# Two-layer modulated transformer with differential and grouped-query attention, gated feed-forward

A Trainium2 kernel in Tile, and a series of changes to it. Each change is traced through the code, then its result is given.

The kernel keeps 640 tokens as eight transposed `xT` tiles in SBUF and runs two layers of norm, projection, attention, output projection and feed-forward. Operands of the large products are split by ScalarE and VectorE into a rounded part and a remainder, and `prod` sums three TensorE products per pair in PSUM. Attention walks 40 units `(pr, t)`: `scores` makes two probability tiles per unit, a short `queue` delays them, and `mix_values` transposes them and multiplies by `V`, while `mod` and `subln` advance one generator step per unit. Weights stream through `raw`, `whi` and `wlo`. Semaphores are derived from tile accesses, and each tag has a fixed number of slots that its tiles take in the order of their first writes.

## The kernel

This version passes the check below.

~~~python
import math
import numpy as np
import concourse.bacc as bacc
import concourse.bass as bass
import concourse.tile as tile
from concourse import mybir
from concourse.bass_utils import run_bass_kernel_spmd
from concourse.masks import make_identity
F32 = mybir.dt.float32
F32R = mybir.dt.float32r
I32 = mybir.dt.int32
AF = mybir.ActivationFunctionType
ALU = mybir.AluOpType
AX = mybir.AxisListType
PSUM = bass.MemoryType.PSUM
P = 128
D = 1024
KC = D // P
DEPTH = 2
SEQ = 128
DEC = 512
NT = SEQ + DEC
NTILE = NT // P
PAST = 256
HID = 2816
GRID_W = 64
HD = 64
EPS = 1e-6
HALF = NT // 2
NKEY = DEC + SEQ + PAST
CTX0 = DEC
OLD0 = DEC + SEQ
PARTS = (8, 8, 6)
class Net:
    def __init__(self, nc, tc, ins, outs, pools):
        self.nc, self.tc, self.ins, self.outs = nc, tc, ins, outs
        self.sb, self.ps = pools
    def t(self, shape, tag, dt=F32, bufs=1):
        return self.sb.tile(shape, dt, tag=tag, name=tag, bufs=bufs)
    def S(self):
        return self.ps.tile([P, 1024], F32, tag="S", name="S", bufs=3)
    def mm(self):
        return self.ps.tile([P, 512], F32, tag="mm", name="mm", bufs=2)
    def acc2(self):
        s = self.S()
        return s, s[:, 0:HALF], s[:, 512:512 + HALF]
    def split(self, hi, lo, src, bias=None):
        nc = self.nc
        if bias is None:
            nc.scalar.activation(hi, src, AF.Copy)
            nc.vector.tensor_tensor(lo, src, hi.bitcast(F32), ALU.subtract)
        else:
            nc.scalar.activation(hi, src, AF.Identity, bias=bias)
            nc.vector.scalar_tensor_tensor(lo, src, bias, hi.bitcast(F32), ALU.add, ALU.subtract)
    def rsqrt(self, out, src, scale, n):
        v = self.nc.vector
        a = self.t([P, 32], "rs_a", bufs=2)[:, :n]
        b = self.t([P, 32], "rs_b", bufs=2)[:, :n]
        c = self.t([P, 32], "rs_c", bufs=2)[:, :n]
        v.tensor_scalar(a, src, scale, EPS, ALU.mult, ALU.add)
        v.tensor_scalar(b.bitcast(I32), a.bitcast(I32), 1, None, ALU.logical_shift_right)
        v.tensor_scalar(c.bitcast(I32), b.bitcast(I32), -1, 0x5F3759DF, ALU.mult, ALU.add)
        for i in range(3):
            v.scalar_tensor_tensor(b, c, -0.5, a, ALU.mult, ALU.mult)
            v.tensor_tensor(b, b, c, ALU.mult)
            v.scalar_tensor_tensor(out if i == 2 else c, b, 1.5, c, ALU.add, ALU.mult)
    def setup(self):
        nc, ins = self.nc, self.ins
        self.ident = self.t([P, P], "ident")
        make_identity(nc, self.ident)
        self.ones = self.t([P, 1], "ones")
        nc.vector.memset(self.ones, 1.0)
        self.rope = self.t([P, 4, 2 * HD], "rope")
        self.rows = []
        for l in range(DEPTH):
            r = self.t([P, P], "rows", bufs=2)
            nc.vector.memset(r, 0.0)
            nc.sync.dma_start(r[0:48], ins["b_mod"][l].rearrange("(r c) -> r c", c=P))
            nc.sync.dma_start(r[48:56], ins["norm_attn"][l].rearrange("(r c) -> r c", c=P))
            nc.sync.dma_start(r[56:64], ins["norm_ffn"][l].rearrange("(r c) -> r c", c=P))
            nc.sync.dma_start(r[64:65], ins["subln"][l:l + 1])
            if l == 0:
                nc.sync.dma_start(r[72:80], ins["c"].rearrange("o (r c) -> (o r) c", c=P))
                nc.sync.dma_start(r[80:88], ins["c_ctx"].rearrange("(r c) -> r c", c=P))
            self.rows.append(r)
        self.vec, self.modT = [], []
        for l in range(DEPTH):
            pt = self.mm()
            nc.tensor.transpose(pt[:, 0:P], self.rows[l], self.ident)
            v = self.t([P, 96], "vec", bufs=2)
            nc.vector.tensor_copy(v, pt[:, 0:96])
            self.vec.append(v)
            self.modT.append(self.t([P, 48, 2], "modT", bufs=2))
        self.cT = self.t([P, KC, 32], "cT")
        nc.vector.memset(self.cT, 0.0)
        nc.scalar.activation(self.cT[:, :, 0], self.vec[0][:, 72:80], AF.Silu)
        nc.scalar.activation(self.cT[:, :, 1], self.vec[0][:, 80:88], AF.Silu)
    def setup_layers(self):
        nc, ins = self.nc, self.ins
        nc.sync.dma_start(self.rope, ins["rope"].rearrange("(t p) d -> p t d", p=P))
        self.gain, self.nlam = [], []
        for l in range(DEPTH):
            g = self.t([P, 4, HD], "gain", bufs=2)
            for i, n in enumerate(("q_norm_a", "k_norm_a", "q_norm_b", "k_norm_b")):
                nc.sync.dma_start(g[:, i], ins[n][l].partition_broadcast(P))
            lv = self.t([P, 4, HD], "P", bufs=3)
            for i, n in enumerate(("lambda_q1", "lambda_q2", "lambda_k1", "lambda_k2")):
                nc.sync.dma_start(lv[:, i], ins[n][l].partition_broadcast(P))
            for i in (0, 2):
                nc.vector.tensor_scalar(g[:, i], g[:, i], HD ** -0.5, None, ALU.mult)
            self.gain.append(g)
            s = self.t([P, 2], "lams", bufs=1)
            nc.vector.tensor_tensor(lv[:, 0:2], lv[:, 0:2], lv[:, 2:4], ALU.mult)
            nc.vector.tensor_reduce(s, lv[:, 0:2], AX.X, ALU.add)
            nc.scalar.activation(s, s, AF.Exp)
            lam = self.t([P, 1], "lam", bufs=2)
            init = 0.8 - 0.6 * math.exp(-0.3 * l)
            nc.vector.scalar_tensor_tensor(lam, s[:, 0:1], init, s[:, 1:2], ALU.add, ALU.subtract)
            self.nlam.append(lam)
            nc.vector.tensor_scalar(self.vec[l][:, 64:65], self.vec[l][:, 64:65], 1.0 - init, None, ALU.mult)
    def load_x(self):
        nc, ins = self.nc, self.ins
        self.xT = [self.t([P, NT], f"x{k}") for k in range(KC)]
        halves = {}
        for h in range(2):
            for t in range(NTILE):
                xt = self.t([P, 512], f"k{h * NTILE + t}")
                src = ins["x_prompt"][0] if t == 0 else ins["x_sample"][0, (t - 1) * P:t * P]
                nc.sync.dma_start(xt, src[:, h * 512:(h + 1) * 512])
                halves[h, t] = xt
        self.stat_begin()
        for k in range(KC):
            ps = self.S()
            for t in range(NTILE):
                nc.tensor.transpose(ps[:, t * P:(t + 1) * P], halves[k // 4, t][:, (k % 4) * P:(k % 4 + 1) * P],
                                    self.ident)
            nc.vector.tensor_copy(self.xT[k], ps[:, 0:NT])
            self.stat_add(k)
    def mod(self, l, g, wide):
        nc = self.nc
        w = self.ins["w_mod"]
        acc = self.mm()
        for k in range(KC):
            src = w[l, k * P:(k + 1) * P, g * 2048:(g + 1) * 2048]
            if wide and k % 2:
                parts = [self.t([P, 1024], tag, bufs=4) for tag in ("whi", "wlo")]
            else:
                raw = self.t([P, 2048], "raw", bufs=2)
                parts = [raw[:, 0:1024], raw[:, 1024:2048]]
            if wide and k % 2:
                for i in range(2):
                    nc.sync.dma_start(parts[i], src[:, i * 1024:(i + 1) * 1024])
            else:
                nc.sync.dma_start(raw, src)
            for j in range(4):
                nc.tensor.matmul(acc[32 * j:32 * j + 32, :], lhsT=self.cT[:, k, :],
                                 rhs=parts[j // 2][:, (j % 2) * 512:(j % 2 + 1) * 512],
                                 start=(k == 0), stop=(k == KC - 1), tile_position=(0, 32 * j))
            if k < KC - 1:
                yield
        m = self.t([P, 512], "P", bufs=3)
        nc.vector.tensor_copy(m, acc)
        pt = self.mm()
        for i in range(4):
            nc.tensor.transpose(pt[:, i * P:(i + 1) * P], m[:, i * P:(i + 1) * P], self.ident)
        for c in range(2):
            src = pt.rearrange("p (i j c) -> p j i c", i=4, j=4)[:, :, :, c]
            dst = self.modT[l][:, 16 * g:16 * g + 16, c].rearrange("p (j i) -> p j i", i=4)
            bias = self.vec[l][:, 16 * g:16 * g + 16].rearrange("p (j i) -> p j i", i=4)
            nc.vector.tensor_tensor(dst, src, bias, ALU.add)
        yield
    def m(self, l, which, k, c):
        return self.modT[l][:, which * KC + k, c:c + 1]
    def stat_begin(self):
        self.ssq = self.t([P, NT], "PT", bufs=2)
    def stat_add(self, k):
        nc = self.nc
        if k == 0:
            nc.scalar.activation(self.ssq, self.xT[0], AF.Square)
        else:
            sq = self.t([P, NT], "P", bufs=3)
            nc.scalar.activation(sq, self.xT[k], AF.Square)
            nc.vector.tensor_tensor(self.ssq, self.ssq, sq, ALU.add)
    def scale_vec(self, l, which):
        nc = self.nc
        a = self.t([P, KC, 2], "A", bufs=2)
        off = 48 if which == 0 else 56
        mo = 8 if which == 0 else 32
        for c in range(2):
            nc.vector.scalar_tensor_tensor(a[:, :, c], self.modT[l][:, mo:mo + KC, c], 1.0,
                                           self.vec[l][:, off:off + KC], ALU.add, ALU.mult)
        return a
    def norm(self, l, which):
        nc = self.nc
        a = self.scale_vec(l, which)
        sh = 0 if which == 0 else 3
        st = self.mm()
        for t in range(NTILE):
            nc.tensor.matmul(st[:, t:t + 1], lhsT=self.ssq[:, t * P:(t + 1) * P], rhs=self.ones, start=True, stop=True)
        r = self.t([P, NTILE], "rstd", bufs=2)
        self.rsqrt(r, st[:, 0:NTILE], 1.0 / D, NTILE)
        rb = self.S()
        for t in range(NTILE):
            nc.tensor.matmul(rb[:, t * P:(t + 1) * P], lhsT=r[:, t:t + 1].broadcast_to([P, P]), rhs=self.ident,
                             start=True, stop=True)
        hi = [self.t([P, NT], f"hi{k}", F32R) for k in range(KC)]
        lo = [self.t([P, NT], f"lo{k}", F32R) for k in range(KC)]
        segs = ((0, P, 1), (P, HALF, 0), (HALF, NT, 0))
        for s, e, c in segs:
            for k in range(KC):
                tmp = self.t([P, NT], "Q", bufs=6)[:, 0:e - s]
                nc.vector.scalar_tensor_tensor(tmp, self.xT[k][:, s:e], a[:, k, c:c + 1], rb[:, s:e],
                                               ALU.mult, ALU.mult)
                self.split(hi[k][:, s:e], lo[k][:, s:e], tmp, bias=self.m(l, sh, k, c))
        return hi, lo
    def wstream(self):
        ins = self.ins
        specs = []
        def rows(w):
            return lambda c0, n: lambda raw: [(raw[:, :, 0:n], w[:, c0:c0 + n].rearrange("(k p) c -> p k c", p=P))]
        for l in range(DEPTH):
            w = ins["w_in"][l]
            for b in self.blocks:
                c0 = b[1]
                key = ("in", l, c0)
                if b[0] == "qb":
                    r0 = b[2]
                    def load(raw, w=w, r0=r0):
                        out = []
                        for r in range(2):
                            for g in range(2):
                                c = 1536 + g * 256 + (r0 + r) * HD
                                out.append((raw[:, :, (2 * r + g) * HD:(2 * r + g + 1) * HD],
                                            w[:, c:c + HD].rearrange("(k p) c -> p k c", p=P)))
                        return out
                else:
                    load = rows(w)(c0, 256)
                for i in range(2):
                    specs.append((key, KC, load, (slice(4 * i, 4 * i + 4), slice(0, 256)), [4, 256]))
            w = ins["w_out"][l]
            for c0 in range(0, D, 256):
                def load(raw, w=w, c0=c0):
                    out = [(raw[:, 0:4, :], w[0:512, c0:c0 + 256].rearrange("(k p) c -> p k c", p=P))]
                    for g in range(2):
                        out.append((raw[g * 64:(g + 1) * 64, 4:8, :],
                                    w[512 + g * 256:512 + (g + 1) * 256, c0:c0 + 256].rearrange("(r p) c -> p r c", p=HD)))
                    return out
                for i in range(2):
                    specs.append((("out", l, c0), KC, load, (slice(0, KC), slice(i * P, (i + 1) * P)), [KC, P]))
            j0 = 0
            for n in PARTS:
                w = ins["w_gate_up"][l]
                for j in range(j0, j0 + n, 2):
                    for i in range(2):
                        for u in range(2):
                            c0 = u * HID + j * P
                            specs.append((("gu", l, c0), KC, rows(w)(c0, 256),
                                          (slice(0, KC), slice(i * P, (i + 1) * P)), [KC, P]))
                w = ins["w_down"][l][j0 * P:(j0 + n) * P]
                for c0 in range(0, D, 256):
                    for i in range(2):
                        specs.append((("dn", l, j0, c0), n, rows(w)(c0, 256),
                                      (slice(0, n), slice(i * P, (i + 1) * P)), [n, P]))
                j0 += n
        self.specs = specs
        self.raws, self.wt, self.pos, self.prepped, self.loaded = {}, {}, 0, 0, 0
    def w_load(self, upto):
        while self.loaded < min(upto, len(self.specs)):
            key, n, load, sl, shape = self.specs[self.loaded]
            if key not in self.raws:
                raw = self.t([P, 2048], "raw", bufs=2)
                v = raw.rearrange("p (k c) -> p k c", c=256)[:, 0:n]
                for dst, src in load(v):
                    self.nc.sync.dma_start(dst, src)
                self.raws[key] = v
            self.loaded += 1
    def w_prep(self, upto):
        upto = min(upto, len(self.specs))
        while self.prepped < upto:
            i = self.prepped
            self.w_load(i + 1)
            key, n, load, sl, shape = self.specs[i]
            src = self.raws[key][:, sl[0], sl[1]]
            hi = self.t([P, 1024], "whi", F32R, bufs=4).rearrange("p (k c) -> p k c", c=shape[1])[:, 0:shape[0]]
            lo = self.t([P, 1024], "wlo", F32R, bufs=4).rearrange("p (k c) -> p k c", c=shape[1])[:, 0:shape[0]]
            self.split(hi, lo, src)
            self.wt[i] = (hi, lo)
            self.prepped += 1
    def w_next(self, ahead=2):
        i = self.pos
        self.w_prep(i + 1 + ahead)
        self.pos += 1
        return self.wt.pop(i)
    def prod(self, out, pairs):
        n = len(pairs)
        for i, ((lh, ll), (rh, rl)) in enumerate(pairs):
            self.nc.tensor.matmul(out, lhsT=lh, rhs=rh, start=(i == 0), stop=False)
            self.nc.tensor.matmul(out, lhsT=lh, rhs=rl, start=False, stop=False)
            self.nc.tensor.matmul(out, lhsT=ll, rhs=rh, start=False, stop=(i == n - 1))
    blocks = (("ka", 512, 0), ("ka", 768, 2), ("kv", 2048, 4), ("va", 1024, 0), ("va", 1280, 256),
              ("qa", 0, 0), ("qa", 256, 2), ("qb", 1536, 0), ("qb", 1792, 2))
    def project(self, l, h):
        self.load_cache(l)
        post, late = None, []
        for i, block in enumerate(self.blocks):
            done = self.project_block(l, h, block, i == len(self.blocks) - 1)
            if post:
                self.project_post(l, late, *post)
            post = done
        self.project_post(l, late, *post)
        for f in late:
            f()
    def project_block(self, l, h, block, final):
        nc = self.nc
        hi, lo = h
        kind, c0, arg = block
        w = [self.w_next(0 if final else 2), self.w_next(0 if final else 2)]
        dst = []
        if kind in ("qa", "qb"):
            pr0 = arg if kind == "qa" else arg + 4
            dst = [self.t([P, NTILE, P], f"q{pr0 + i}") for i in range(2)]
            self.q.update({pr0 + i: dst[i] for i in range(2)})
        elif kind == "ka":
            dst = [self.t([P, NTILE, P], "Q", bufs=6) for i in range(2)]
        elif kind == "kv":
            dst = [self.t([P, NTILE, P], "Q", bufs=6)]
        nh = 2 * len(dst)
        ss = self.t([P, NTILE * 4], "ss", bufs=2)[:, 0:NTILE * nh] if nh else None
        for t0, nt in ((0, 2), (2, 2), (4, 1)):
            ps = self.S() if nt == 2 else self.mm()
            for i in range(nt):
                tt = (t0 + i) * P
                self.prod(ps[:, i * 512:i * 512 + 256],
                          [((hi[k][:, tt:tt + P], lo[k][:, tt:tt + P]),
                            (w[k // 4][0][:, k % 4], w[k // 4][1][:, k % 4])) for k in range(KC)])
            pv = ps.rearrange("p (t c) -> p t c", c=512)[:, 0:nt]
            if kind == "va":
                nc.scalar.activation(self.V[:, t0:t0 + nt, arg:arg + 256], pv[:, :, 0:256], AF.Copy)
                continue
            for i, d in enumerate(dst):
                nc.scalar.activation(d[:, t0:t0 + nt, :], pv[:, :, i * P:(i + 1) * P], AF.Copy)
            if kind == "kv":
                nc.scalar.activation(self.V[:, t0:t0 + nt, 512:640], pv[:, :, P:2 * P], AF.Copy)
            sq = self.t([P, 2, 256], "P", bufs=3)[:, 0:nt, 0:nh * HD]
            nc.scalar.activation(sq, pv[:, :, 0:nh * HD], AF.Square)
            nc.vector.tensor_reduce(ss.rearrange("p (t h) -> p t h", t=NTILE)[:, t0:t0 + nt],
                                    sq.rearrange("p t (h d) -> p t h d", d=HD), AX.X, ALU.add)
        return kind, arg, dst, ss
    def project_post(self, l, late, kind, arg, dst, ss):
        nc, outs = self.nc, self.outs
        for f in late:
            f()
        late.clear()
        if kind == "va":
            if arg:
                late.append(lambda: nc.sync.dma_start(outs["dv"][0, l].rearrange("s h d -> s (h d)"),
                                                      self.V[:, 0, 0:512]))
            return
        nh = 2 * len(dst)
        r = self.t([P, NTILE * 4], "rq", bufs=2)[:, 0:NTILE * nh]
        self.rsqrt(r, ss, 1.0 / HD, NTILE * nh)
        r = r.rearrange("p (t h) -> p t h", t=NTILE)
        gi = {"qa": 0, "ka": 1, "qb": 2, "kv": 3}[kind]
        for i, d in enumerate(dst):
            self.finish_heads(l, d, r[:, :, 2 * i:2 * i + 2], gi)
            pr = arg + i
            if kind == "ka":
                late.append(lambda d=d, pr=pr: nc.sync.dma_start(
                    outs["dk"][0, l, :, pr].rearrange("s c d -> s (c d)"), d[:, 0]))
            elif kind == "kv":
                late.append(lambda d=d: nc.sync.dma_start(outs["gk"][0, l].rearrange("s h d -> s (h d)"), d[:, 0]))
                late.append(lambda: nc.sync.dma_start(outs["gv"][0, l].rearrange("s h d -> s (h d)"),
                                                      self.V[:, 0, 512:640]))
            if kind in ("ka", "kv"):
                self.stack_keys(l, pr, d)
    def finish_heads(self, l, d, r, gi):
        nc = self.nc
        v = d.rearrange("p t (h e) -> p t h e", e=HD)
        nc.vector.tensor_tensor(v, v, r.unsqueeze(3).broadcast_to([P, NTILE, 2, HD]), ALU.mult)
        f = d.rearrange("p t (h e) -> p (t h) e", e=HD)
        nc.gpsimd.tensor_tensor(f, f, self.gain[l][:, gi:gi + 1].broadcast_to([P, 2 * NTILE, HD]), ALU.mult)
        lat = v[:, 1:NTILE]
        tmp = self.t([P, 4, 2, HD], "PT", bufs=2)
        hh = HD // 2
        cos, sin = self.rope[:, :, 0:HD], self.rope[:, :, HD:2 * HD]
        for a in range(2):
            s = sin[:, :, a * hh:(a + 1) * hh].unsqueeze(2).broadcast_to([P, 4, 2, hh])
            nc.gpsimd.tensor_tensor(tmp[:, :, :, a * hh:(a + 1) * hh], lat[:, :, :, (1 - a) * hh:(2 - a) * hh], s,
                                    ALU.mult)
        nc.vector.tensor_tensor(lat, lat, cos.unsqueeze(2).broadcast_to([P, 4, 2, HD]), ALU.mult)
        nc.vector.tensor_tensor(lat, lat, tmp, ALU.add)
    def load_cache(self, l):
        nc, ins = self.nc, self.ins
        self.q = {}
        self.V = self.t([P, NTILE + 2, 640], "V")
        self.ks, self.ck = {}, {}
        for pr in range(5):
            ck = self.t([P, 2, P], f"q{pr + 3}")
            old = ins["cache_diff_k"][0, l, :, pr] if pr < 4 else ins["cache_gqa_k"][0, l]
            nc.sync.dma_start(ck, old.rearrange("(t p) a d -> p t (a d)", p=P))
            self.ck[pr] = ck
        nc.sync.dma_start(self.V[:, NTILE:, 0:512], ins["cache_diff_v"][0, l].rearrange("(t p) h d -> p t (h d)", p=P))
        nc.sync.dma_start(self.V[:, NTILE:, 512:640], ins["cache_gqa_v"][0, l].rearrange("(t p) h d -> p t (h d)", p=P))
    def stack_keys(self, l, pr, d):
        nc = self.nc
        ka = self.t([P, NKEY], f"k{2 * pr}", F32R)
        kb = self.t([P, NKEY], f"k{2 * pr + 1}", F32R)
        self.ks[pr] = (ka, kb)
        ck = self.ck[pr]
        ps = self.S()
        tiles = [d[:, t] for t in range(1, NTILE)] + [d[:, 0]] + [ck[:, t] for t in range(2)]
        for i, src in enumerate(tiles):
            nc.tensor.transpose(ps[:, i * P:(i + 1) * P], src, self.ident)
        src = ps[:, 0:NKEY]
        nc.scalar.activation(ka[0:64], src[0:64], AF.Copy)
        nc.scalar.activation(kb[64:128], src[64:128], AF.Copy)
        nc.vector.tensor_tensor(ka[64:128], src[0:64], ka[0:64].bitcast(F32), ALU.subtract)
        nc.vector.tensor_tensor(kb[0:64], src[64:128], kb[64:128].bitcast(F32), ALU.subtract)
    def scores(self, Q, j, ks, t):
        nc = self.nc
        Qd, Ql = Q[j], Q[2]
        s = self.S()
        n = P if t == 0 else DEC + PAST
        cols = slice(t * P, (t + 1) * P)
        regs = ((0, P, CTX0),) if t == 0 else ((0, DEC, 0), (DEC, DEC + PAST, OLD0))
        kk = ks[j]
        for a, b, k0 in regs:
            nc.tensor.matmul(s[:, a:b], lhsT=Qd[:, cols], rhs=kk[:, k0:k0 + b - a], start=True, stop=False)
            nc.tensor.matmul(s[:, a:b], lhsT=Ql[64 * j:64 * j + 64, cols], rhs=kk[64 * j:64 * j + 64, k0:k0 + b - a],
                             start=False, stop=True)
        mx = self.t([P, 1], "mx", bufs=8)
        nc.vector.tensor_reduce(mx, s[:, 0:n], AX.X, ALU.max, negate=True)
        p = self.t([P, 1024], "whi", bufs=4)[:, 0:n] if j == 0 else self.t([P, 768], "P", bufs=3)[:, 0:n]
        den = self.t([P, 1], "den", bufs=8)
        nc.scalar.activation(p, s[:, 0:n], AF.Exp, bias=mx, accum_out=den)
        r = self.t([P, 1], "rden", bufs=8)
        nc.vector.reciprocal(r, den)
        return p, r
    def stack_queries(self, pr):
        nc = self.nc
        ps = self.S()
        for t in range(NTILE):
            nc.tensor.transpose(ps[:, t * P:(t + 1) * P], self.q[pr][:, t], self.ident)
        Q = [self.t([P, NT], "Q", F32R, bufs=6) for _ in range(3)]
        src = ps[:, 0:NT]
        for j in range(2):
            half = src[64 * j:64 * j + 64]
            nc.scalar.activation(Q[j][64 * j:64 * j + 64], half, AF.Copy)
            nc.sync.dma_start(Q[j][64 - 64 * j:128 - 64 * j].bitcast(F32), Q[j][64 * j:64 * j + 64].bitcast(F32))
            nc.vector.tensor_tensor(Q[2][64 * j:64 * j + 64], half, Q[j][64 * j:64 * j + 64].bitcast(F32), ALU.subtract)
        return Q
    def weights(self, l, isA, num):
        nc = self.nc
        (p0, r0), (p1, r1) = num
        if isA:
            nc.gpsimd.tensor_scalar(p1, p1, r1, self.nlam[l], ALU.mult, ALU.mult)
            nc.vector.scalar_tensor_tensor(p0, p0, r0, p1, ALU.mult, ALU.subtract)
            return [p0]
        nc.gpsimd.tensor_scalar(p0, p0, r0, 1.0, ALU.mult, ALU.mult)
        nc.gpsimd.tensor_scalar(p1, p1, r1, 1.0, ALU.mult, ALU.mult)
        return [p0, p1]
    def mix_values(self, l, pr, t, num, mix):
        nc = self.nc
        isA = pr < 4
        vi = [0] if t == 0 else list(range(1, NTILE + 2))
        n = len(vi) * P
        pts = []
        for j, p in enumerate(self.weights(l, isA, num)):
            if t or not j:
                ps = self.S()
            c0 = 0 if t else j * P
            for i in range(len(vi)):
                nc.tensor.transpose(ps[:, c0 + i * P:c0 + (i + 1) * P], p[:, i * P:(i + 1) * P], self.ident)
            pt = self.t([P, 1024], "wlo", bufs=4)[:, 0:n]
            if j:
                nc.vector.tensor_copy(pt, ps[:, c0:c0 + n])
            else:
                nc.scalar.activation(pt, ps[:, c0:c0 + n], AF.Copy)
            pts.append(pt)
        if t == 1:
            self.o = self.mm()
        o = self.o[:, (t - 1) * P:t * P] if t else ps[:, 512:512 + P]
        for i, v in enumerate(vi):
            first, last = i == 0, i == len(vi) - 1
            if isA:
                nc.tensor.matmul(o, lhsT=self.V[:, v, pr * P:(pr + 1) * P], rhs=pts[0][:, i * P:(i + 1) * P],
                                 start=first, stop=last)
            else:
                for j in range(2):
                    nc.tensor.matmul(o[64 * j:64 * j + 64], lhsT=self.V[:, v, 512 + 64 * j:576 + 64 * j],
                                     rhs=pts[j][:, i * P:(i + 1) * P], start=first, stop=last,
                                     tile_position=(0, 64 * j))
        if t in (0, 4):
            cols = slice(P, NT) if t else slice(0, P)
            src = self.o if t else o
            if isA:
                nc.vector.tensor_copy(self.q[pr].rearrange("p t c -> p (t c)")[:, cols], src)
            else:
                self.split(mix[0][pr][:, cols], mix[1][pr][:, cols], src)
    def attention(self, l):
        mix = ([self.t([P, NT], f"hi{k}", F32R) for k in range(KC)],
               [self.t([P, NT], f"lo{k}", F32R) for k in range(KC)])
        units = [(pr, t) for pr in range(8) for t in (1, 2, 3, 4, 0)]
        side = [self.mod(l, 1, False), self.mod(l, 2, False)]
        if l + 1 < DEPTH:
            side.append(self.mod(l + 1, 0, False))
        norm = self.subln(l, mix)
        Q = {0: self.stack_queries(0)}
        queue = []
        for u, (pr, t) in enumerate(units):
            ks = self.ks[pr if pr < 4 else 4]
            queue.append((pr, t, [self.scores(Q[pr], j, ks, t) for j in range(2)]))
            if t == 2 and pr < 7:
                Q[pr + 1] = self.stack_queries(pr + 1)
            if len(queue) > 2:
                a, b, num = queue.pop(0)
                self.mix_values(l, a, b, num, mix)
            if u >= 22:
                next(norm, None)
            while side:
                if next(side[0], self) is not self:
                    break
                side.pop(0)
            if not side and u > 32:
                self.w_load(self.pos + 4)
        for a, b, num in queue:
            self.mix_values(l, a, b, num, mix)
        return mix
    def subln(self, l, mix):
        nc = self.nc
        hi, lo = mix
        st = self.S()
        for h in range(4):
            o = self.q[h].rearrange("p t c -> p (t c)")
            sq = self.t([P, NT], "P", bufs=3)
            nc.scalar.activation(sq, o, AF.Square)
            for t in range(NTILE):
                c = h * NTILE + t
                nc.tensor.matmul(st[:, c:c + 1], lhsT=sq[:, t * P:(t + 1) * P], rhs=self.ones, start=True, stop=True)
        r = self.t([P, 4 * NTILE], "rsub", bufs=1)
        self.rsqrt(r, st[:, 0:4 * NTILE], 1.0 / P, 4 * NTILE)
        for h in range(4):
            yield
            o = self.q[h].rearrange("p t c -> p (t c)")
            rb = self.S()
            for t in range(NTILE):
                c = h * NTILE + t
                nc.tensor.matmul(rb[:, t * P:(t + 1) * P], lhsT=r[:, c:c + 1].broadcast_to([P, P]), rhs=self.ident,
                                 start=True, stop=True)
            nc.vector.scalar_tensor_tensor(o, o, self.vec[l][:, 64:65], rb[:, 0:NT], ALU.mult, ALU.mult)
            self.split(hi[h], lo[h], o)
    def residual(self, l, act, which, n, last):
        nc = self.nc
        hi, lo = act
        if last:
            self.stat_begin()
        for mb in range(KC):
            w = self.w_next()
            s, a0, a1 = self.acc2()
            for out, c in ((a0, 0), (a1, HALF)):
                self.prod(out, [((w[0][:, k], w[1][:, k]), (hi[k][:, c:c + HALF], lo[k][:, c:c + HALF]))
                                for k in range(n)])
            x = self.xT[mb]
            for b, e, c, src in ((0, P, 1, a0[:, 0:P]), (P, HALF, 0, a0[:, P:HALF]), (HALF, NT, 0, a1)):
                nc.vector.scalar_tensor_tensor(x[:, b:e], src, self.m(l, which, mb, c), x[:, b:e], ALU.mult, ALU.add)
            if last:
                self.stat_add(mb)
    def ffn(self, l, h):
        nc = self.nc
        hi, lo = h
        for pi, n in enumerate(PARTS):
            ahi = [None] * n
            alo = [None] * n
            for j in range(n):
                wg = self.w_next()
                g, g0, g1 = self.acc2()
                for out, c in ((g0, 0), (g1, HALF)):
                    self.prod(out, [((wg[0][:, k], wg[1][:, k]), (hi[k][:, c:c + HALF], lo[k][:, c:c + HALF]))
                                    for k in range(KC)])
                sg = self.t([P, 2, HALF], "P", bufs=3)
                nc.scalar.activation(sg, g.rearrange("p (t c) -> p t c", c=512)[:, :, 0:HALF], AF.Silu)
                wu = self.w_next()
                u, u0, u1 = self.acc2()
                for out, c in ((u0, 0), (u1, HALF)):
                    self.prod(out, [((wu[0][:, k], wu[1][:, k]), (hi[k][:, c:c + HALF], lo[k][:, c:c + HALF]))
                                    for k in range(KC)])
                nc.vector.tensor_tensor(sg, u.rearrange("p (t c) -> p t c", c=512)[:, :, 0:HALF], sg, ALU.mult)
                ahi[j] = self.t([P, NT], f"k{j}", F32R)
                alo[j] = self.t([P, NT], f"q{j}", F32R)
                self.split(ahi[j], alo[j], sg.rearrange("p t c -> p (t c)"))
            self.residual(l, (ahi, alo), 5, n, pi == len(PARTS) - 1 and l < DEPTH - 1)
    def store(self):
        nc = self.nc
        for k in range(KC):
            ps = self.S()
            for t in range(NTILE):
                nc.tensor.transpose(ps[:, t * P:(t + 1) * P], self.xT[k][:, t * P:(t + 1) * P], self.ident)
            o = self.t([P, NTILE, P], "Q", bufs=6)
            src = ps[:, 0:NT].rearrange("p (t c) -> p t c", c=P)
            if k % 2:
                nc.vector.tensor_copy(o, src)
            else:
                nc.scalar.copy(o, src)
            nc.sync.dma_start(self.outs["yp"][0][:, k * P:(k + 1) * P], o[:, 0])
            nc.sync.dma_start(self.outs["ys"][0][:, k * P:(k + 1) * P].rearrange("(t p) c -> p t c", p=P), o[:, 1:])
    def run(self):
        self.wstream()
        self.setup()
        self.load_x()
        for _ in self.mod(0, 0, True):
            pass
        self.setup_layers()
        for l in range(DEPTH):
            self.w_prep(self.pos + 2)
            self.project(l, self.norm(l, 0))
            mix = self.attention(l)
            self.residual(l, mix, 2, KC, True)
            self.ffn(l, self.norm(l, 1))
        self.store()
_INS = ("x_prompt", "x_sample", "cache_diff_k", "cache_diff_v", "cache_gqa_k", "cache_gqa_v", "c", "c_ctx", "w_mod",
        "b_mod", "norm_attn", "w_in", "q_norm_a", "k_norm_a", "lambda_q1", "lambda_k1", "lambda_q2", "lambda_k2",
        "subln", "q_norm_b", "k_norm_b", "w_out", "norm_ffn", "w_gate_up", "w_down")
_OUTS = (("yp", (1, SEQ, D)), ("ys", (1, DEC, D)), ("dk", (1, DEPTH, SEQ, 4, 2, HD)), ("dv", (1, DEPTH, SEQ, 4, 2 * HD)),
         ("gk", (1, DEPTH, SEQ, 2, HD)), ("gv", (1, DEPTH, SEQ, 2, HD)))
def rope_table():
    t = np.arange(DEC)
    freqs = np.float32(10000.0) ** (-np.arange(0, HD // 2, 2, dtype=np.float32) / np.float32(HD // 2))
    row = (t // GRID_W).astype(np.float32)[:, None] * freqs
    col = (t % GRID_W).astype(np.float32)[:, None] * freqs
    ang = np.concatenate([row, col], axis=-1).astype(np.float32)
    c, s = np.cos(ang), np.sin(ang)
    return np.ascontiguousarray(np.concatenate([c, c, -s, s], axis=-1).astype(np.float32))
def kernel(**inputs):
    nc = bacc.Bacc("TRN2", target_bir_lowering=False, num_devices=1, dynamic_dma_scratch_size=1024)
    arrays, ins, outs = {}, {}, {}
    for name in _INS + ("rope",):
        a = rope_table() if name == "rope" else np.ascontiguousarray(inputs[name])
        arrays["in_" + name] = a
        ins[name] = nc.dram_tensor("in_" + name, a.shape, mybir.dt.from_np(a.dtype), kind="ExternalInput").ap()
    for name, shape in _OUTS:
        outs[name] = nc.dram_tensor("out_" + name, shape, F32, kind="ExternalOutput").ap()
    with tile.TileContext(nc, schedule_with_timeline_sim=True) as tc:
        with tc.tile_pool(name="sb", bufs=1) as sb, tc.tile_pool(name="ps", bufs=1, space=PSUM) as ps:
            Net(nc, tc, ins, outs, (sb, ps)).run()
    r = run_bass_kernel_spmd(nc, [arrays], core_ids=[0])
    got = r.results[0]
    return tuple(got["out_" + name] for name, _ in _OUTS)
~~~

## The check

Each version is built for the chip and then run in the instruction-level simulator with its race detector on. The run must end, and the outputs must be finite and agree with the reference within bounds. A version can fail by a data race (a PSUM bank conflict among them), a semaphore race, a deadlock, NaN or inf, wrong values, a read of memory that it has not written, or a refusal by the build. The simulator fills memory that was never written with NaN and refuses most reads of bytes that still belong to an earlier tile. Tile gives a tile its slot at its first write; tiles of one tag take their slots in the order in which the code first writes them, while other ready work may be reordered; a deadlock over slots is found when the kernel is built.

## Change 1, to the kernel above

~~~diff
--- before.py
+++ after.py
@@ -35,14 +35,20 @@
     def __init__(self, nc, tc, ins, outs, pools):
         self.nc, self.tc, self.ins, self.outs = nc, tc, ins, outs
         self.sb, self.ps = pools
+        self.flip = 0
     def t(self, shape, tag, dt=F32, bufs=1):
         return self.sb.tile(shape, dt, tag=tag, name=tag, bufs=bufs)
     def S(self):
-        return self.ps.tile([P, 1024], F32, tag="S", name="S", bufs=3)
+        return self.ps.tile([P, 1024], F32, tag="S", name="S", bufs=2)
+    def T(self):
+        return self.ps.tile([P, 1024], F32, tag="T", name="T", bufs=1)
+    def ST(self):
+        self.flip = (self.flip + 1) % 3
+        return self.S() if self.flip else self.T()
     def mm(self):
         return self.ps.tile([P, 512], F32, tag="mm", name="mm", bufs=2)
     def acc2(self):
-        s = self.S()
+        s = self.ST()
         return s, s[:, 0:HALF], s[:, 512:512 + HALF]
     def split(self, hi, lo, src, bias=None):
         nc = self.nc
@@ -130,7 +136,7 @@
                 halves[h, t] = xt
         self.stat_begin()
         for k in range(KC):
-            ps = self.S()
+            ps = self.ST()
             for t in range(NTILE):
                 nc.tensor.transpose(ps[:, t * P:(t + 1) * P], halves[k // 4, t][:, (k % 4) * P:(k % 4 + 1) * P],
                                     self.ident)
@@ -199,7 +205,7 @@
             nc.tensor.matmul(st[:, t:t + 1], lhsT=self.ssq[:, t * P:(t + 1) * P], rhs=self.ones, start=True, stop=True)
         r = self.t([P, NTILE], "rstd", bufs=2)
         self.rsqrt(r, st[:, 0:NTILE], 1.0 / D, NTILE)
-        rb = self.S()
+        rb = self.T()
         for t in range(NTILE):
             nc.tensor.matmul(rb[:, t * P:(t + 1) * P], lhsT=r[:, t:t + 1].broadcast_to([P, P]), rhs=self.ident,
                              start=True, stop=True)
@@ -407,7 +413,7 @@
         kb = self.t([P, NKEY], f"k{2 * pr + 1}", F32R)
         self.ks[pr] = (ka, kb)
         ck = self.ck[pr]
-        ps = self.S()
+        ps = self.T()
         tiles = [d[:, t] for t in range(1, NTILE)] + [d[:, 0]] + [ck[:, t] for t in range(2)]
         for i, src in enumerate(tiles):
             nc.tensor.transpose(ps[:, i * P:(i + 1) * P], src, self.ident)
@@ -428,17 +434,17 @@
             nc.tensor.matmul(s[:, a:b], lhsT=Qd[:, cols], rhs=kk[:, k0:k0 + b - a], start=True, stop=False)
             nc.tensor.matmul(s[:, a:b], lhsT=Ql[64 * j:64 * j + 64, cols], rhs=kk[64 * j:64 * j + 64, k0:k0 + b - a],
                              start=False, stop=True)
-        mx = self.t([P, 1], "mx", bufs=8)
+        mx = self.t([P, 1], "mx", bufs=4)
         nc.vector.tensor_reduce(mx, s[:, 0:n], AX.X, ALU.max, negate=True)
-        p = self.t([P, 1024], "whi", bufs=4)[:, 0:n] if j == 0 else self.t([P, 768], "P", bufs=3)[:, 0:n]
-        den = self.t([P, 1], "den", bufs=8)
+        p = self.t([P, 1024], "whi", bufs=4)[:, 0:n]
+        den = self.t([P, 1], "den", bufs=4)
         nc.scalar.activation(p, s[:, 0:n], AF.Exp, bias=mx, accum_out=den)
-        r = self.t([P, 1], "rden", bufs=8)
+        r = self.t([P, 1], "rden", bufs=4)
         nc.vector.reciprocal(r, den)
         return p, r
     def stack_queries(self, pr):
         nc = self.nc
-        ps = self.S()
+        ps = self.T()
         for t in range(NTILE):
             nc.tensor.transpose(ps[:, t * P:(t + 1) * P], self.q[pr][:, t], self.ident)
         Q = [self.t([P, NT], "Q", F32R, bufs=6) for _ in range(3)]
@@ -446,7 +452,7 @@
         for j in range(2):
             half = src[64 * j:64 * j + 64]
             nc.scalar.activation(Q[j][64 * j:64 * j + 64], half, AF.Copy)
-            nc.sync.dma_start(Q[j][64 - 64 * j:128 - 64 * j].bitcast(F32), Q[j][64 * j:64 * j + 64].bitcast(F32))
+            nc.scalar.activation(Q[j][64 - 64 * j:128 - 64 * j], half, AF.Copy)
             nc.vector.tensor_tensor(Q[2][64 * j:64 * j + 64], half, Q[j][64 * j:64 * j + 64].bitcast(F32), ALU.subtract)
         return Q
     def weights(self, l, isA, num):
@@ -467,15 +473,12 @@
         pts = []
         for j, p in enumerate(self.weights(l, isA, num)):
             if t or not j:
-                ps = self.S()
+                ps = self.T()
             c0 = 0 if t else j * P
             for i in range(len(vi)):
                 nc.tensor.transpose(ps[:, c0 + i * P:c0 + (i + 1) * P], p[:, i * P:(i + 1) * P], self.ident)
             pt = self.t([P, 1024], "wlo", bufs=4)[:, 0:n]
-            if j:
-                nc.vector.tensor_copy(pt, ps[:, c0:c0 + n])
-            else:
-                nc.scalar.activation(pt, ps[:, c0:c0 + n], AF.Copy)
+            nc.scalar.activation(pt, ps[:, c0:c0 + n], AF.Copy)
             pts.append(pt)
         if t == 1:
             self.o = self.mm()
@@ -510,12 +513,12 @@
         for u, (pr, t) in enumerate(units):
             ks = self.ks[pr if pr < 4 else 4]
             queue.append((pr, t, [self.scores(Q[pr], j, ks, t) for j in range(2)]))
-            if t == 2 and pr < 7:
+            if t == 3 and pr < 7:
                 Q[pr + 1] = self.stack_queries(pr + 1)
-            if len(queue) > 2:
+            if len(queue) > 1:
                 a, b, num = queue.pop(0)
                 self.mix_values(l, a, b, num, mix)
-            if u >= 22:
+            if u >= 21:
                 next(norm, None)
             while side:
                 if next(side[0], self) is not self:
@@ -523,13 +526,13 @@
                 side.pop(0)
             if not side and u > 32:
                 self.w_load(self.pos + 4)
-        for a, b, num in queue:
-            self.mix_values(l, a, b, num, mix)
+        a, b, num = queue.pop(0)
+        self.mix_values(l, a, b, num, mix)
         return mix
     def subln(self, l, mix):
         nc = self.nc
         hi, lo = mix
-        st = self.S()
+        st = self.mm()
         for h in range(4):
             o = self.q[h].rearrange("p t c -> p (t c)")
             sq = self.t([P, NT], "P", bufs=3)
@@ -542,7 +545,7 @@
         for h in range(4):
             yield
             o = self.q[h].rearrange("p t c -> p (t c)")
-            rb = self.S()
+            rb = self.T()
             for t in range(NTILE):
                 c = h * NTILE + t
                 nc.tensor.matmul(rb[:, t * P:(t + 1) * P], lhsT=r[:, c:c + 1].broadcast_to([P, P]), rhs=self.ident,
@@ -592,7 +595,7 @@
     def store(self):
         nc = self.nc
         for k in range(KC):
-            ps = self.S()
+            ps = self.ST()
             for t in range(NTILE):
                 nc.tensor.transpose(ps[:, t * P:(t + 1) * P], self.xT[k][:, t * P:(t + 1) * P], self.ident)
             o = self.t([P, NTILE, P], "Q", bufs=6)
~~~

This change splits the three `S` slots into two `S` and one `T`, takes `st` in `subln` from `mm`, keeps one fewer unit in the attention `queue`, and holds both probability tiles in `whi`. Two things are to be checked: whether the four `whi` slots cover every tile awaiting `mix_values`, and whether `st` gets an `mm` slot without waiting on work that itself waits for `st`.

`scores` writes two `whi` tiles per unit, and `if len(queue) > 1:` mixes the older unit before the next `scores`. Two units are held at once, 2 × 2 = 4 tiles, and the last projection block calls `w_next(0 ...)`, so no weight tile stays in `whi`. The four slots cover the queue.

Each `mod` generator takes eight steps, one per unit. In layer 0 `self.mod(l + 1, 0, False)` runs at `u` = 16 to 23, and its `acc` holds one `mm` slot throughout. At `u` = 21 `mix_values` for (4, 1) takes the other as `self.o`. Then `subln` asks for `st`, a third tile for two slots.

`acc` is freed by the copy into `m`, whose `P` slot comes after four `sq`. Three `sq` fill `P`; their readers are the matmuls into `st`, so the fourth `sq` and `m` wait. `self.o` is freed after (4, 4), but the `T` tile of (4, 3) stands behind `rb`, which needs `r`, computed from `st`. Both holders wait for `st`, and `st` waits for them.

Verdict: it deadlocks.

Result: the version deadlocked.

~~~text
DeadlockException: Deadlock detected!
Tile V_8894 (needed by I-8905, InstDMACopy from kernel.py::408) is waiting for a slot of tag 'V' (without tag= or offset=, a tile's tag is its name) of pool 'sb' (bufs=1); all of that tag's slots are held by V_462.
Tile P_3196 (needed by I-3197, InstActivation from kernel.py::539) is waiting for a slot of tag 'P' (without tag= or offset=, a tile's tag is its name) of pool 'sb' (bufs=3); all of that tag's slots are held by P_3175, P_3182, P_3189.
Tile mm_3174 (needed by I-3177, InstMatmult from kernel.py::542) is waiting for a slot of tag 'mm' (without tag= or offset=, a tile's tag is its name) of pool 'ps' (bufs=2); all of that tag's slots are held by mm_2919, mm_3161.
[cut]
~~~

## Change 2, to the kernel above

~~~diff
--- before.py
+++ after.py
@@ -35,14 +35,20 @@
     def __init__(self, nc, tc, ins, outs, pools):
         self.nc, self.tc, self.ins, self.outs = nc, tc, ins, outs
         self.sb, self.ps = pools
+        self.flip = 0
     def t(self, shape, tag, dt=F32, bufs=1):
         return self.sb.tile(shape, dt, tag=tag, name=tag, bufs=bufs)
     def S(self):
-        return self.ps.tile([P, 1024], F32, tag="S", name="S", bufs=3)
+        return self.ps.tile([P, 1024], F32, tag="S", name="S", bufs=2)
+    def T(self):
+        return self.ps.tile([P, 1024], F32, tag="T", name="T", bufs=1)
+    def ST(self):
+        self.flip = (self.flip + 1) % 3
+        return self.S() if self.flip else self.T()
     def mm(self):
         return self.ps.tile([P, 512], F32, tag="mm", name="mm", bufs=2)
     def acc2(self):
-        s = self.S()
+        s = self.ST()
         return s, s[:, 0:HALF], s[:, 512:512 + HALF]
     def split(self, hi, lo, src, bias=None):
         nc = self.nc
@@ -130,7 +136,7 @@
                 halves[h, t] = xt
         self.stat_begin()
         for k in range(KC):
-            ps = self.S()
+            ps = self.ST()
             for t in range(NTILE):
                 nc.tensor.transpose(ps[:, t * P:(t + 1) * P], halves[k // 4, t][:, (k % 4) * P:(k % 4 + 1) * P],
                                     self.ident)
@@ -199,7 +205,7 @@
             nc.tensor.matmul(st[:, t:t + 1], lhsT=self.ssq[:, t * P:(t + 1) * P], rhs=self.ones, start=True, stop=True)
         r = self.t([P, NTILE], "rstd", bufs=2)
         self.rsqrt(r, st[:, 0:NTILE], 1.0 / D, NTILE)
-        rb = self.S()
+        rb = self.T()
         for t in range(NTILE):
             nc.tensor.matmul(rb[:, t * P:(t + 1) * P], lhsT=r[:, t:t + 1].broadcast_to([P, P]), rhs=self.ident,
                              start=True, stop=True)
@@ -438,7 +444,7 @@
         return p, r
     def stack_queries(self, pr):
         nc = self.nc
-        ps = self.S()
+        ps = self.T()
         for t in range(NTILE):
             nc.tensor.transpose(ps[:, t * P:(t + 1) * P], self.q[pr][:, t], self.ident)
         Q = [self.t([P, NT], "Q", F32R, bufs=6) for _ in range(3)]
@@ -446,7 +452,7 @@
         for j in range(2):
             half = src[64 * j:64 * j + 64]
             nc.scalar.activation(Q[j][64 * j:64 * j + 64], half, AF.Copy)
-            nc.sync.dma_start(Q[j][64 - 64 * j:128 - 64 * j].bitcast(F32), Q[j][64 * j:64 * j + 64].bitcast(F32))
+            nc.scalar.activation(Q[j][64 - 64 * j:128 - 64 * j], half, AF.Copy)
             nc.vector.tensor_tensor(Q[2][64 * j:64 * j + 64], half, Q[j][64 * j:64 * j + 64].bitcast(F32), ALU.subtract)
         return Q
     def weights(self, l, isA, num):
@@ -467,15 +473,12 @@
         pts = []
         for j, p in enumerate(self.weights(l, isA, num)):
             if t or not j:
-                ps = self.S()
+                ps = self.T()
             c0 = 0 if t else j * P
             for i in range(len(vi)):
                 nc.tensor.transpose(ps[:, c0 + i * P:c0 + (i + 1) * P], p[:, i * P:(i + 1) * P], self.ident)
             pt = self.t([P, 1024], "wlo", bufs=4)[:, 0:n]
-            if j:
-                nc.vector.tensor_copy(pt, ps[:, c0:c0 + n])
-            else:
-                nc.scalar.activation(pt, ps[:, c0:c0 + n], AF.Copy)
+            nc.scalar.activation(pt, ps[:, c0:c0 + n], AF.Copy)
             pts.append(pt)
         if t == 1:
             self.o = self.mm()
@@ -510,12 +513,12 @@
         for u, (pr, t) in enumerate(units):
             ks = self.ks[pr if pr < 4 else 4]
             queue.append((pr, t, [self.scores(Q[pr], j, ks, t) for j in range(2)]))
-            if t == 2 and pr < 7:
+            if t == 3 and pr < 7:
                 Q[pr + 1] = self.stack_queries(pr + 1)
-            if len(queue) > 2:
+            if len(queue) > 1:
                 a, b, num = queue.pop(0)
                 self.mix_values(l, a, b, num, mix)
-            if u >= 22:
+            if u >= 21:
                 next(norm, None)
             while side:
                 if next(side[0], self) is not self:
@@ -523,13 +526,13 @@
                 side.pop(0)
             if not side and u > 32:
                 self.w_load(self.pos + 4)
-        for a, b, num in queue:
-            self.mix_values(l, a, b, num, mix)
+        a, b, num = queue.pop(0)
+        self.mix_values(l, a, b, num, mix)
         return mix
     def subln(self, l, mix):
         nc = self.nc
         hi, lo = mix
-        st = self.S()
+        st = self.mm()
         for h in range(4):
             o = self.q[h].rearrange("p t c -> p (t c)")
             sq = self.t([P, NT], "P", bufs=3)
@@ -542,7 +545,7 @@
         for h in range(4):
             yield
             o = self.q[h].rearrange("p t c -> p (t c)")
-            rb = self.S()
+            rb = self.T()
             for t in range(NTILE):
                 c = h * NTILE + t
                 nc.tensor.matmul(rb[:, t * P:(t + 1) * P], lhsT=r[:, c:c + 1].broadcast_to([P, P]), rhs=self.ident,
@@ -592,7 +595,7 @@
     def store(self):
         nc = self.nc
         for k in range(KC):
-            ps = self.S()
+            ps = self.ST()
             for t in range(NTILE):
                 nc.tensor.transpose(ps[:, t * P:(t + 1) * P], self.xT[k][:, t * P:(t + 1) * P], self.ident)
             o = self.t([P, NTILE, P], "Q", bufs=6)
@@ -639,7 +642,7 @@
         ins[name] = nc.dram_tensor("in_" + name, a.shape, mybir.dt.from_np(a.dtype), kind="ExternalInput").ap()
     for name, shape in _OUTS:
         outs[name] = nc.dram_tensor("out_" + name, shape, F32, kind="ExternalOutput").ap()
-    with tile.TileContext(nc, schedule_with_timeline_sim=True) as tc:
+    with tile.TileContext(nc) as tc:
         with tc.tile_pool(name="sb", bufs=1) as sb, tc.tile_pool(name="ps", bufs=1, space=PSUM) as ps:
             Net(nc, tc, ins, outs, (sb, ps)).run()
     r = run_bass_kernel_spmd(nc, [arrays], core_ids=[0])
~~~

This change splits `S` into two `S` slots and one `T`, takes `st` in `subln` from `mm`, shortens the attention `queue`, and drops `schedule_with_timeline_sim=True`. Two things are to be checked: whether `st` gets an `mm` slot beside `self.o` and the `acc` of `mod` without a cycle through `P`, and whether the single final `queue.pop(0)` leaves no unit unmixed.

Each `mod` generator yields eight times, once per unit, so in layer 0 `self.mod(l + 1, 0, False)` spans `u` = 16 to 23. Its `acc` keeps one `mm` slot until the copy into `m`. At `u` = 21 `mix_values` for (4, 1) puts `self.o` in the second slot, to be read out at (4, 4). `subln` starts in the same pass, and `st` is a third `mm` tile.

`P` has three slots. After the second probability tile of (4, 2) its order is four `sq`, those of (4, 3) and (4, 4), then `m`. Unit (4, 2) is mixed ahead of `rb` and gives its slot up, so three `sq` fill `P`. Their readers are the matmuls into `st`. The fourth `sq` waits, and behind it `m`, which frees `acc`, and both probabilities, which `self.o` needs. With `mm` 2 of 2 and `P` 3 of 3, the circle closes on `st`.

From `u` = 1 on every pass leaves one unit queued, so `queue.pop(0)` takes (7, 0) and none is missed. The slots still deadlock the build.

Verdict: it deadlocks.

Result: the version deadlocked.

~~~text
DeadlockException: Deadlock detected!
Tile V_8894 (needed by I-8905, InstDMACopy from kernel.py::408) is waiting for a slot of tag 'V' (without tag= or offset=, a tile's tag is its name) of pool 'sb' (bufs=1); all of that tag's slots are held by V_462.
Tile mm_3174 (needed by I-3177, InstMatmult from kernel.py::542) is waiting for a slot of tag 'mm' (without tag= or offset=, a tile's tag is its name) of pool 'ps' (bufs=2); all of that tag's slots are held by mm_2919, mm_3161.
Tile S_3323 (needed by I-3324, InstMatmult from kernel.py::434) is waiting for a slot of tag 'S' (without tag= or offset=, a tile's tag is its name) of pool 'ps' (bufs=2); all of that tag's slots are held by S_3237, S_3311.
[cut]
~~~

## Change 3, to the kernel above

~~~diff
--- before.py
+++ after.py
@@ -35,14 +35,20 @@
     def __init__(self, nc, tc, ins, outs, pools):
         self.nc, self.tc, self.ins, self.outs = nc, tc, ins, outs
         self.sb, self.ps = pools
+        self.flip = 0
     def t(self, shape, tag, dt=F32, bufs=1):
         return self.sb.tile(shape, dt, tag=tag, name=tag, bufs=bufs)
     def S(self):
-        return self.ps.tile([P, 1024], F32, tag="S", name="S", bufs=3)
+        return self.ps.tile([P, 1024], F32, tag="S", name="S", bufs=2)
+    def T(self):
+        return self.ps.tile([P, 1024], F32, tag="T", name="T", bufs=1)
+    def ST(self):
+        self.flip = (self.flip + 1) % 3
+        return self.S() if self.flip else self.T()
     def mm(self):
         return self.ps.tile([P, 512], F32, tag="mm", name="mm", bufs=2)
     def acc2(self):
-        s = self.S()
+        s = self.ST()
         return s, s[:, 0:HALF], s[:, 512:512 + HALF]
     def split(self, hi, lo, src, bias=None):
         nc = self.nc
@@ -130,7 +136,7 @@
                 halves[h, t] = xt
         self.stat_begin()
         for k in range(KC):
-            ps = self.S()
+            ps = self.ST()
             for t in range(NTILE):
                 nc.tensor.transpose(ps[:, t * P:(t + 1) * P], halves[k // 4, t][:, (k % 4) * P:(k % 4 + 1) * P],
                                     self.ident)
@@ -199,7 +205,7 @@
             nc.tensor.matmul(st[:, t:t + 1], lhsT=self.ssq[:, t * P:(t + 1) * P], rhs=self.ones, start=True, stop=True)
         r = self.t([P, NTILE], "rstd", bufs=2)
         self.rsqrt(r, st[:, 0:NTILE], 1.0 / D, NTILE)
-        rb = self.S()
+        rb = self.T()
         for t in range(NTILE):
             nc.tensor.matmul(rb[:, t * P:(t + 1) * P], lhsT=r[:, t:t + 1].broadcast_to([P, P]), rhs=self.ident,
                              start=True, stop=True)
@@ -438,7 +444,7 @@
         return p, r
     def stack_queries(self, pr):
         nc = self.nc
-        ps = self.S()
+        ps = self.T()
         for t in range(NTILE):
             nc.tensor.transpose(ps[:, t * P:(t + 1) * P], self.q[pr][:, t], self.ident)
         Q = [self.t([P, NT], "Q", F32R, bufs=6) for _ in range(3)]
@@ -446,7 +452,7 @@
         for j in range(2):
             half = src[64 * j:64 * j + 64]
             nc.scalar.activation(Q[j][64 * j:64 * j + 64], half, AF.Copy)
-            nc.sync.dma_start(Q[j][64 - 64 * j:128 - 64 * j].bitcast(F32), Q[j][64 * j:64 * j + 64].bitcast(F32))
+            nc.scalar.activation(Q[j][64 - 64 * j:128 - 64 * j], half, AF.Copy)
             nc.vector.tensor_tensor(Q[2][64 * j:64 * j + 64], half, Q[j][64 * j:64 * j + 64].bitcast(F32), ALU.subtract)
         return Q
     def weights(self, l, isA, num):
@@ -467,7 +473,7 @@
         pts = []
         for j, p in enumerate(self.weights(l, isA, num)):
             if t or not j:
-                ps = self.S()
+                ps = self.T()
             c0 = 0 if t else j * P
             for i in range(len(vi)):
                 nc.tensor.transpose(ps[:, c0 + i * P:c0 + (i + 1) * P], p[:, i * P:(i + 1) * P], self.ident)
@@ -542,7 +548,7 @@
         for h in range(4):
             yield
             o = self.q[h].rearrange("p t c -> p (t c)")
-            rb = self.S()
+            rb = self.T()
             for t in range(NTILE):
                 c = h * NTILE + t
                 nc.tensor.matmul(rb[:, t * P:(t + 1) * P], lhsT=r[:, c:c + 1].broadcast_to([P, P]), rhs=self.ident,
@@ -592,7 +598,7 @@
     def store(self):
         nc = self.nc
         for k in range(KC):
-            ps = self.S()
+            ps = self.ST()
             for t in range(NTILE):
                 nc.tensor.transpose(ps[:, t * P:(t + 1) * P], self.xT[k][:, t * P:(t + 1) * P], self.ident)
             o = self.t([P, NTILE, P], "Q", bufs=6)
~~~

This change splits the three `S` slots into two `S` and one `T`, alternates some users through `ST()`, and replaces the DMA in `stack_queries` with a ScalarE copy. Two things are to be checked: whether `stack_queries`, `mix_values` and `rb` can take turns on the one `T` slot without a cycle, and whether the copy fills the other 64 partitions of `Q[j]` with the same values.

`stack_queries` fills a `T` tile with five transposes and reads it out into `Q` before returning. `mix_values` copies each `T` tile into `pt` before the next `self.T()`; at `t == 0` one tile holds the transposes and the output at column 512, read at the end of the call. `rb` is read before the following `yield`. In code order one `T` tile is live at a time, and each needs only earlier data.

`st` stays in `S`, where the tiles of earlier `scores` are read out by then, so the `sq` tiles drain through `P`. `mm` holds `acc` and `self.o`, two of two. The earliest unfinished instruction always has its slot, so no circle forms.

`half` is 64 partitions of `ps`. Both `AF.Copy` lines read it and write F32R, one to partitions `64 * j`, the other to `64 - 64 * j`, so both halves get equal roundings and all 128 partitions are written. The SBUF page of the Trainium skill gives each operand its own start address and the instruction one channel count, so the shift is expressible.

Verdict: it passes the check.

Result: the version passed the check.

## Change 4, on top of change 3

~~~diff
--- before.py
+++ after.py
@@ -413,7 +413,7 @@
         kb = self.t([P, NKEY], f"k{2 * pr + 1}", F32R)
         self.ks[pr] = (ka, kb)
         ck = self.ck[pr]
-        ps = self.S()
+        ps = self.T()
         tiles = [d[:, t] for t in range(1, NTILE)] + [d[:, 0]] + [ck[:, t] for t in range(2)]
         for i, src in enumerate(tiles):
             nc.tensor.transpose(ps[:, i * P:(i + 1) * P], src, self.ident)
@@ -434,12 +434,12 @@
             nc.tensor.matmul(s[:, a:b], lhsT=Qd[:, cols], rhs=kk[:, k0:k0 + b - a], start=True, stop=False)
             nc.tensor.matmul(s[:, a:b], lhsT=Ql[64 * j:64 * j + 64, cols], rhs=kk[64 * j:64 * j + 64, k0:k0 + b - a],
                              start=False, stop=True)
-        mx = self.t([P, 1], "mx", bufs=8)
+        mx = self.t([P, 1], "mx", bufs=4)
         nc.vector.tensor_reduce(mx, s[:, 0:n], AX.X, ALU.max, negate=True)
-        p = self.t([P, 1024], "whi", bufs=4)[:, 0:n] if j == 0 else self.t([P, 768], "P", bufs=3)[:, 0:n]
-        den = self.t([P, 1], "den", bufs=8)
+        p = self.t([P, 1024], "whi", bufs=4)[:, 0:n]
+        den = self.t([P, 1], "den", bufs=4)
         nc.scalar.activation(p, s[:, 0:n], AF.Exp, bias=mx, accum_out=den)
-        r = self.t([P, 1], "rden", bufs=8)
+        r = self.t([P, 1], "rden", bufs=4)
         nc.vector.reciprocal(r, den)
         return p, r
     def stack_queries(self, pr):
@@ -478,10 +478,7 @@
             for i in range(len(vi)):
                 nc.tensor.transpose(ps[:, c0 + i * P:c0 + (i + 1) * P], p[:, i * P:(i + 1) * P], self.ident)
             pt = self.t([P, 1024], "wlo", bufs=4)[:, 0:n]
-            if j:
-                nc.vector.tensor_copy(pt, ps[:, c0:c0 + n])
-            else:
-                nc.scalar.activation(pt, ps[:, c0:c0 + n], AF.Copy)
+            nc.scalar.activation(pt, ps[:, c0:c0 + n], AF.Copy)
             pts.append(pt)
         if t == 1:
             self.o = self.mm()
@@ -516,12 +513,12 @@
         for u, (pr, t) in enumerate(units):
             ks = self.ks[pr if pr < 4 else 4]
             queue.append((pr, t, [self.scores(Q[pr], j, ks, t) for j in range(2)]))
-            if t == 2 and pr < 7:
+            if t == 3 and pr < 7:
                 Q[pr + 1] = self.stack_queries(pr + 1)
-            if len(queue) > 2:
+            if len(queue) > 1:
                 a, b, num = queue.pop(0)
                 self.mix_values(l, a, b, num, mix)
-            if u >= 22:
+            if u >= 21:
                 next(norm, None)
             while side:
                 if next(side[0], self) is not self:
~~~

This change moves `stack_keys` to `T`, holds both probability tiles in `whi`, cuts `mx`, `den` and `rden` to four slots, shortens the attention `queue`, and starts `subln` one unit earlier. Two things are to be checked: whether four `whi` slots cover all units awaiting `mix_values`, and whether `self.q[0]` to `self.q[3]` are completely written in program order before `subln` reads them.

`scores` now writes two `whi` tiles and two `rden` tiles per unit. `if len(queue) > 1:` pops the older unit in the same pass, so no more than two units wait when `scores` runs: 4 `whi` and 4 `rden`. `mx` ends at the Exp and `den` at the reciprocal, so they need fewer. The last projection block uses `w_next(0 ...)`, which leaves no weight tile in `whi`, and the loop over `queue` mixes the one remaining unit before `residual` prepares weights. `stack_keys` reads its `T` tile out within the call.

With this queue, pass `u` mixes unit `u - 1`. `self.q[3]` gets columns 128 to 639 from (3, 4), unit 18, and columns 0 to 127 from (3, 0), unit 19, mixed at `u` = 20. `next(norm, None)` first runs at `u` = 21, after that pass's `mix_values`, so all four `self.q` tiles are complete when `sq` reads them. `st` is an `S` tile, read out by `rsqrt` before the first `yield`, while `acc` and `self.o` fill `mm`.

Verdict: it passes the check.

Result: the version passed the check.

## Change 5, on top of change 3

~~~diff
--- before.py
+++ after.py
@@ -478,10 +478,7 @@
             for i in range(len(vi)):
                 nc.tensor.transpose(ps[:, c0 + i * P:c0 + (i + 1) * P], p[:, i * P:(i + 1) * P], self.ident)
             pt = self.t([P, 1024], "wlo", bufs=4)[:, 0:n]
-            if j:
-                nc.vector.tensor_copy(pt, ps[:, c0:c0 + n])
-            else:
-                nc.scalar.activation(pt, ps[:, c0:c0 + n], AF.Copy)
+            nc.scalar.activation(pt, ps[:, c0:c0 + n], AF.Copy)
             pts.append(pt)
         if t == 1:
             self.o = self.mm()
@@ -535,7 +532,7 @@
     def subln(self, l, mix):
         nc = self.nc
         hi, lo = mix
-        st = self.S()
+        st = self.mm()
         for h in range(4):
             o = self.q[h].rearrange("p t c -> p (t c)")
             sq = self.t([P, NT], "P", bufs=3)
@@ -598,7 +595,7 @@
     def store(self):
         nc = self.nc
         for k in range(KC):
-            ps = self.ST()
+            ps = self.S()
             for t in range(NTILE):
                 nc.tensor.transpose(ps[:, t * P:(t + 1) * P], self.xT[k][:, t * P:(t + 1) * P], self.ident)
             o = self.t([P, NTILE, P], "Q", bufs=6)
~~~

This change makes every `pt` copy in `mix_values` a ScalarE copy, takes `st` in `subln` from `mm` instead of `S`, and has `store` use only `S`. Two things are to be checked: whether the `S` slots in `store` are freed by each copy into `o`, and whether `st` gets one of two `mm` slots without waiting on work ordered behind its own `sq` tiles or `rb`.

`store` takes one `S` tile per `k`, fills it with five transposes, and copies all 640 columns into `o`. Nothing reads the tile afterwards, so each copy frees its slot and two slots suffice.

In layer 0 `self.mod(l + 1, 0, False)` runs from `u` = 16 to 23, and its `acc` holds one `mm` slot. With `len(queue) > 2`, pass 22 mixes (4, 1), and `self.o` takes the second. `subln` then asks for `st`, which has no slot. The second probabilities of (4, 2) and (4, 3) are in `P`. Unit (4, 2) is mixed ahead of `rb`, so two `sq` enter beside (4, 3): three of three.

Those `sq` are read by matmuls into `st`. Unit (4, 3) gives its slot up only in `mix_values`, whose `T` tile stands behind `rb`, and `rb` needs `r` from `st`. The third `sq` waits, and behind it in `P` stand the tile of (4, 4), which must be mixed to free `self.o`, and `m`, which must be written to free `acc`. Every path returns to `st`, a deadlock.

Verdict: it deadlocks.

Result: the version deadlocked.

~~~text
DeadlockException: Deadlock detected!
Tile V_8894 (needed by I-8905, InstDMACopy from kernel.py::408) is waiting for a slot of tag 'V' (without tag= or offset=, a tile's tag is its name) of pool 'sb' (bufs=1); all of that tag's slots are held by V_462.
Tile raw_4419 (needed by I-4420, InstDMACopy from kernel.py::280) is waiting for a slot of tag 'raw' (without tag= or offset=, a tile's tag is its name) of pool 'sb' (bufs=2); all of that tag's slots are held by raw_3927, raw_3931.
Tile S_3360 (needed by I-3361, InstMatmult from kernel.py::434) is waiting for a slot of tag 'S' (without tag= or offset=, a tile's tag is its name) of pool 'ps' (bufs=2); all of that tag's slots are held by S_3282, S_3350.
[cut]
~~~

## Change 6, on top of change 4

~~~diff
--- before.py
+++ after.py
@@ -413,7 +413,7 @@
         kb = self.t([P, NKEY], f"k{2 * pr + 1}", F32R)
         self.ks[pr] = (ka, kb)
         ck = self.ck[pr]
-        ps = self.T()
+        ps = self.S()
         tiles = [d[:, t] for t in range(1, NTILE)] + [d[:, 0]] + [ck[:, t] for t in range(2)]
         for i, src in enumerate(tiles):
             nc.tensor.transpose(ps[:, i * P:(i + 1) * P], src, self.ident)
@@ -434,12 +434,12 @@
             nc.tensor.matmul(s[:, a:b], lhsT=Qd[:, cols], rhs=kk[:, k0:k0 + b - a], start=True, stop=False)
             nc.tensor.matmul(s[:, a:b], lhsT=Ql[64 * j:64 * j + 64, cols], rhs=kk[64 * j:64 * j + 64, k0:k0 + b - a],
                              start=False, stop=True)
-        mx = self.t([P, 1], "mx", bufs=4)
+        mx = self.t([P, 1], "mx", bufs=8)
         nc.vector.tensor_reduce(mx, s[:, 0:n], AX.X, ALU.max, negate=True)
-        p = self.t([P, 1024], "whi", bufs=4)[:, 0:n]
-        den = self.t([P, 1], "den", bufs=4)
+        p = self.t([P, 1024], "whi", bufs=4)[:, 0:n] if j == 0 else self.t([P, 768], "P", bufs=3)[:, 0:n]
+        den = self.t([P, 1], "den", bufs=8)
         nc.scalar.activation(p, s[:, 0:n], AF.Exp, bias=mx, accum_out=den)
-        r = self.t([P, 1], "rden", bufs=4)
+        r = self.t([P, 1], "rden", bufs=8)
         nc.vector.reciprocal(r, den)
         return p, r
     def stack_queries(self, pr):
@@ -526,13 +526,13 @@
                 side.pop(0)
             if not side and u > 32:
                 self.w_load(self.pos + 4)
-        for a, b, num in queue:
-            self.mix_values(l, a, b, num, mix)
+        a, b, num = queue.pop(0)
+        self.mix_values(l, a, b, num, mix)
         return mix
     def subln(self, l, mix):
         nc = self.nc
         hi, lo = mix
-        st = self.S()
+        st = self.T()
         for h in range(4):
             o = self.q[h].rearrange("p t c -> p (t c)")
             sq = self.t([P, NT], "P", bufs=3)
~~~

This change returns `stack_keys` to `S`, the second probability tile to `P` and the small tiles to eight slots, mixes one unit after the attention loop, and takes `st` in `subln` from `T`. Two things are to be checked: whether the queue holds exactly one unit when the loop ends, and whether `st` can release the one `T` slot before `rb` and later `mix_values` tiles need it.

There are 40 units. Pass `u` = 0 leaves one in `queue`; each later pass appends one, finds `len(queue) > 1`, and pops one. After `u` = 39 exactly (7, 0) remains, and `queue.pop(0)` mixes it, so columns 0 to 127 of `mix[0][7]` and `mix[1][7]` are written.

At `u` = 21 `mix_values` for (4, 1) reads out its `T` tiles, and then `subln` writes `st` by 20 one-column matmuls. At that point `P` holds the second probability of (4, 2), so two slots remain for four `sq`; each is freed by its five matmuls, which need only `st`. The first operation of `rsqrt` reads `st` and writes `a`, before the first `yield`, and that ends `st`.

The next `T` users come at `u` = 22: `stack_queries(5)`, `mix_values` for (4, 2), then `rb`. All follow `st` in code, and nothing that `st` needs follows it. `mm` holds `acc` and `self.o`, two of two, and `m` finds `P` drained of `sq` at `u` = 23. No circle forms.

Verdict: it passes the check.

Result: the version passed the check.

## Change 7, on top of change 3

~~~diff
--- before.py
+++ after.py
@@ -413,7 +413,7 @@
         kb = self.t([P, NKEY], f"k{2 * pr + 1}", F32R)
         self.ks[pr] = (ka, kb)
         ck = self.ck[pr]
-        ps = self.S()
+        ps = self.T()
         tiles = [d[:, t] for t in range(1, NTILE)] + [d[:, 0]] + [ck[:, t] for t in range(2)]
         for i, src in enumerate(tiles):
             nc.tensor.transpose(ps[:, i * P:(i + 1) * P], src, self.ident)
@@ -434,12 +434,12 @@
             nc.tensor.matmul(s[:, a:b], lhsT=Qd[:, cols], rhs=kk[:, k0:k0 + b - a], start=True, stop=False)
             nc.tensor.matmul(s[:, a:b], lhsT=Ql[64 * j:64 * j + 64, cols], rhs=kk[64 * j:64 * j + 64, k0:k0 + b - a],
                              start=False, stop=True)
-        mx = self.t([P, 1], "mx", bufs=8)
+        mx = self.t([P, 1], "mx", bufs=4)
         nc.vector.tensor_reduce(mx, s[:, 0:n], AX.X, ALU.max, negate=True)
-        p = self.t([P, 1024], "whi", bufs=4)[:, 0:n] if j == 0 else self.t([P, 768], "P", bufs=3)[:, 0:n]
-        den = self.t([P, 1], "den", bufs=8)
+        p = self.t([P, 1024], "whi", bufs=4)[:, 0:n]
+        den = self.t([P, 1], "den", bufs=4)
         nc.scalar.activation(p, s[:, 0:n], AF.Exp, bias=mx, accum_out=den)
-        r = self.t([P, 1], "rden", bufs=8)
+        r = self.t([P, 1], "rden", bufs=4)
         nc.vector.reciprocal(r, den)
         return p, r
     def stack_queries(self, pr):
@@ -529,13 +529,13 @@
                 side.pop(0)
             if not side and u > 32:
                 self.w_load(self.pos + 4)
-        for a, b, num in queue:
-            self.mix_values(l, a, b, num, mix)
+        a, b, num = queue.pop(0)
+        self.mix_values(l, a, b, num, mix)
         return mix
     def subln(self, l, mix):
         nc = self.nc
         hi, lo = mix
-        st = self.S()
+        st = self.T()
         for h in range(4):
             o = self.q[h].rearrange("p t c -> p (t c)")
             sq = self.t([P, NT], "P", bufs=3)
~~~

This change moves `stack_keys` and `st` in `subln` to `T`, holds both probability tiles in `whi`, cuts the small tiles to four slots, and replaces the final loop over `queue` with one `queue.pop(0)`. Two things are to be checked: whether four `whi` slots suffice under `len(queue) > 2` without a cycle, and whether every unit has passed through `mix_values` when `attention` returns `mix`.

`scores` writes two `whi` tiles per unit, and `len(queue) > 2` lets three units stand in the queue, six tiles for four slots. `scores` of unit `u` therefore waits for `mix_values` of unit `u - 2`, printed after it. That call takes `T`, `wlo`, `mm` and, from `pr` = 4 on, the `hi` and `lo` tiles of `mix`; `scores` takes `S`, `mx`, `whi`, `den` and `rden`. They share no tag and the call reads only older units, so it can run first and free two slots. No circle forms.

From `u` = 2 on each pass leaves two units queued, so after `u` = 39 the queue holds (7, 4) and (7, 0). The single `queue.pop(0)` mixes (7, 4), which writes columns 128 to 639 of `mix[0][7]`. Columns 0 to 127 belong to (7, 0), which is never mixed.

`mix[0][7]` is a new `hi7` tile in the one slot that `norm` used. In `residual` the first product with `k` = 7 reads `hi[7][:, 0:320]`, whose first 128 columns still belong to the `hi7` of `norm`. `lo7` has the same gap but is read one matmul later. A chip would multiply stale values.

Verdict: it reads memory that it has not written, or goes out of bounds.

Result: the version read memory that it had not written, or went out of bounds.

~~~text
RuntimeError: Attempt to read data for sbuf tensor hi7_2086 (id: 258) accessed memory that's potentially conflicting with
  - hi7_357 (line 40, 
~~~
